# A change to a kernel

A Trainium2 kernel in raw Bass. Each change is traced through the code before it is run; then its result is given, and at the end why.

## The inputs

From the reference program:

~~~python
D_MODEL = 1024
BATCH = 1
SEQ = 256
DEPTH = 2
MEM_LEN = 256
EPS = 1e-6
GLA_HEADS = 4
GLA_DV = 96
GLA_DK = 48
GLA_QK = GLA_HEADS * GLA_DK
GLA_WIDTH = GLA_HEADS * GLA_DV
GLA_GATE_RANK = 16
GLA_TAU = 16.0
GLA_CHUNK = 64
CONV_WIDTH = 256
CONV_K = 3
MLA_HEADS = 6
MLA_NOPE = 64
MLA_ROPE = 32
MLA_V = 64
MLA_Q_RANK = 256
MLA_KV_RANK = 256
MLA_WIDTH = MLA_HEADS * MLA_V
ROPE_BASE = 10000.0
Q_BLOCK = 128
D_MIX = GLA_WIDTH + CONV_WIDTH + MLA_WIDTH
MEM_HEADS = 4
MEM_HEAD_DIM = 128
MEM_INNER = MEM_HEADS * MEM_HEAD_DIM
IN_SPLITS = (GLA_QK, GLA_QK, GLA_WIDTH, GLA_GATE_RANK, GLA_WIDTH,
             CONV_WIDTH, CONV_WIDTH, CONV_WIDTH, CONV_WIDTH,
             MLA_Q_RANK, MLA_KV_RANK, MLA_ROPE, MLA_WIDTH)
IN_WIDTH = sum(IN_SPLITS)
N_A_LAYERS = DEPTH // 2
N_B_LAYERS = DEPTH - N_A_LAYERS
D_FF = 2816
RMS_EPS = 1e-6
S5_GROUP_CH = 16
S5_GROUPS = D_MODEL // S5_GROUP_CH
S5_STATE = 64
DT_MIN = 0.001
DT_MAX = 0.1
N_HEADS = 16
HEAD_DIM = D_MODEL // N_HEADS
def setup_inputs(seed=0):
    out = dict(first_inputs(seed))
    for name, value in second_inputs(seed + 1).items():
        if name != "x":
            out[name + "_2"] = value
    return out
def setup_inputs(seed=0):
    import zlib
    import numpy as np
    out = dict(_drawn_inputs(seed))
    spreads = {}
    factors = {'gla_b_gate': 8.0,
     'gla_norm': 4.701,
     'mla_q_norm': 8.0,
     'mla_kv_norm': 8.0,
     'norm_xattn': 8.0,
     'norm_mem': 8.0,
     'ffn1_norm_2': 4.89,
     'mix_norm_2': 6.037,
     'ffn2_norm_2': 5.372,
     's5_a_re_2': 64.0,
     's5_a_im_2': 2.713,
     's5_log_dt_2': 2.806,
     's5_b_re_2': 3.773,
     's5_b_im_2': 3.841,
     's5_c_re_2': 3.835,
     's5_c_im_2': 3.807,
     'kv_norm_2': 8.0,
     'k_norm_cmp_2': 31.417,
     'k_norm_slc_2': 8.0,
     'k_norm_win_2': 8.0,
     'cmp_pos_k_2': 8.0,
     'q_norm_2': 8.0,
     'cmp_pos_v_2': 8.0}
    for name, (base, spread) in spreads.items():
        noise = np.random.default_rng([zlib.crc32(name.encode()), seed]).standard_normal(out[name].shape)
        drawn = base * np.exp(spread * noise) if base else spread * noise
        out[name] = __import__('jax').numpy.asarray(drawn.astype(out[name].dtype))
    for name, factor in factors.items():
        out[name] = (out[name] * factor).astype(out[name].dtype)
    return out
~~~

## The kernel

This version passes the check below. Parts that the changes do not touch are left out, as marked.

~~~python
import math
from contextlib import ExitStack
import numpy as np
import concourse.bass as bass
from concourse import mybir
F32 = mybir.dt.float32
F32R = mybir.dt.float32r
I32 = mybir.dt.int32
U8 = mybir.dt.uint8
ALU = mybir.AluOpType
ACT = mybir.ActivationFunctionType
AX = mybir.AxisListType
P = 128
SEQ, D, DEPTH = 256, 1024, 2
# ... lines 15 to 40 left out
NJ = GROUPS // 2
# ... lines 42 to 51 left out
RING = 6
UNIT = 1024
MAGIC = 12582912.0
# ... lines 55 to 64 left out
def bc(ap, axis, n):
    a = [list(x) for x in ap.ap]
    a.insert(axis, [0, n])
    return bass.AP(tensor=ap.tensor, offset=ap.offset, ap=a)
class Book:
# ... lines 70 to 75 left out
    def done(self, sem, *labels, frees=()):
        n = self.count[sem] = self.count.get(sem, 0) + 1
        for x in labels:
            assert x not in self.seen, x
            self.seen[x] = (sem, n)
        for bank in frees:
            self.new_frees.setdefault(bank, []).append((sem, n))
        return self.sems[sem], 1
    def when(self, label):
        if not self.final:
            return self.sems["weights_used"], 1
        sem, n = self.values[label]
        return self.sems[sem], n
# ... lines 89 to 93 left out
def build(nc, book, d, out, bias_rows):
    ctx = ExitStack()
    done, when = book.done, book.when
    with ctx:
# ... lines 98 to 117 left out
        arena = sb("arena", [P, ARENA])
# ... lines 119 to 201 left out
        def sem(name):
            sems[name] = ctx.enter_context(nc.semaphore(name))
            return sems[name]
        w_landed = [sem(f"weights_landed{i}") for i in range(RING)]
        hi_ready, lo_ready, used = sem("weights_hi"), sem("weights_lo"), sem("weights_used")
        silu_done, hid_done, ftp_done, fhi_done, flo_done = (
            sem("ffn_silu"), sem("ffn_hidden"), sem("ffn_turned"), sem("ffn_hidden_hi"), sem("ffn_hidden_lo"))
        for e in ("pe", "act", "dve", "pool"):
            for s in ("setup", "lift", "norm", "acc", "gla", "conv", "mla", "softmax", "mem", "s5", "nsa", "cmp"):
                sem(f"{s}_{e}")
        loads = {}
        def load_sem(name):
            loads[name] = sem(f"load_{name}")
# ... lines 215 to 264 left out
        def hi_parts(act, end):
            for u in range(conv_next["act"], min(end, N_UNITS)):
                s = u % RING
                act.wait_ge(w_landed[s], 32 * (u // RING + 1))
                if u >= RING:
                    act.wait_ge(used, u - RING + 1)
                nc.scalar.activation(w_hi[:, s, 0:size(u)], w_raw[:, s, 0:size(u)], ACT.Copy).then_inc(hi_ready, 1)
            conv_next["act"] = max(end, conv_next["act"])
        def lo_parts(dve, end):
            for u in range(conv_next["dve"], min(end, N_UNITS)):
                s = u % RING
                dve.wait_ge(hi_ready, u + 1)
                nc.vector.tensor_tensor(w_lo[:, s, 0:size(u)], w_raw[:, s, 0:size(u)],
                                        w_hi[:, s, 0:size(u)].bitcast(F32), ALU.subtract).then_inc(lo_ready, 1)
            conv_next["dve"] = max(end, conv_next["dve"])
# ... lines 280 to 296 left out
        def pe_chunk(pe, name, x_first=0, lifted=None, after={}, tiles_last=False, tiles_first=None):
            first, n_units, n = chunks[name]
            banks = [take(pe, "A", f"{name}.t{t}") for t in range(T)]
            k, kts = x_first, sum(units[u][1] for u in range(first, first + n_units))
            for u in range(first, first + n_units):
                s = u % RING
                pe.wait_ge(lo_ready, u + 1)
                n_in, final = units[u][1], u == first + n_units - 1
                order = [(i, t) for i in range(n_in) for t in range(T)]
                if tiles_last and final or tiles_first and u == first:
                    order.sort(key=lambda x: x[1])
                for i, t in order:
                    if tiles_first and u == first and i == 0:
                        pe.wait_ge(*when(f"{tiles_first}{t}"))
                    if lifted and t == 0:
                        pe.wait_ge(*when(f"{lifted}.lo{k + i - x_first}"))
                    xh, xl = x_hi[:, k + i, t * P:(t + 1) * P], x_lo[:, k + i, t * P:(t + 1) * P]
                    whi, wlo = w_hi[:, s, i * n:(i + 1) * n], w_lo[:, s, i * n:(i + 1) * n]
                    o = psum[:, banks[t], 0:n]
                    nc.tensor.matmul(o, xh, whi, start=(k + i == x_first), stop=False)
                    nc.tensor.matmul(o, xh, wlo, start=False, stop=False)
                    last = nc.tensor.matmul(o, xl, whi, start=False, stop=(k + i == x_first + kts - 1))
                    if i == n_in - 1 and t == T - 1:
                        last.then_inc(used, 1)
                    elif final and tiles_last and i == n_in - 1:
                        last.then_inc(*done("acc_pe", f"{name}.full{t}"))
                    if t == T - 1 and k + i + 1 - x_first in after and not (final and tiles_last):
                        after[k + i + 1 - x_first]()
                k += n_in
        def chunk_start(name):
            return chunks[name][0]
        def chunk_end(name):
            return chunks[name][0] + chunks[name][1]
# ... lines 330 to 339 left out
        def act_lift(act, tag, n, g, first=0, pairs=None):
# ... lines 341 to 348 left out
        def dve_lift(dve, tag, n, g, first=0, pairs=None):
# ... lines 350 to 404 left out
        def dve_residual(dve, tag, names, before={}):
# ... lines 406 to 498 left out
        def pe_attend(pe, tag, jobs, pv, between={}):
# ... lines 500 to 513 left out
        def act_attend(act, tag, jobs, between={}):
            n = len(jobs)
            m = AHEAD
            for j in range(m):
                act_exp(act, tag, j, jobs[j])
            for j in range(n):
                if j + m < n:
                    act_exp(act, tag, j + m, jobs[j + m])
                if j in between:
                    between[j]()
                act_turned(act, tag, j, jobs[j])
        def dve_attend(dve, tag, jobs, between={}):
# ... lines 526 to 548 left out
        def mem_jobs(l):
            jobs = []
            for t in range(T):
                for a in range(MEM_H // 2):
                    jobs.append(dict(
                        nk=SEQ, scale=mem_scale[:, l, 0, t:t + 1], minus=mem_scale[:, l, 1, t:t + 1], gate=None,
                        q=[xqT[:, 2 * a + i, t * P:(t + 1) * P] for i in range(2)],
                        k=[mem_kT[:, 2 * a + i, :] for i in range(2)],
                        late=None, bias=None, slots=slots_first, ready=[f"mem{l}.qT1"], a=a, t=t))
            return jobs
# ... lines 559 to 566 left out
        def sp_setup(sp):
            sp.dma_start(mix[:, :, :], d["mem"][0].rearrange("(t p) n -> p t n", p=P)).then_inc(loads["x"], 16)
# ... lines 569 to 603 left out
        def layer_rows(eng, l):
            if l:
                eng.wait_ge(*when("gla0.o_gain1"))
                eng.wait_ge(*when("conv0.w2"))
                eng.wait_ge(*when("gla0.z"))
                eng.wait_ge(*when("gla0.gz"))
            s = loads[f"layer{l}"]
            eng.dma_start(bgate[:, :], rows(d["gla_b_gate"][l])).then_inc(s, 16)
            eng.dma_start(gnorm[:, :], rows(d["gla_norm"][l])).then_inc(s, 16)
            eng.dma_start(wconv[:, :, :], rows(d["conv_w"][l])).then_inc(s, 16)
            eng.dma_start(wgate[0:GLA_RANK, :], d["gla_w_gate"][l]).then_inc(s, 16)
# ... lines 615 to 646 left out
        def pool_zero(pool, l):
            if l:
                pool.wait_ge(*when(f"mla{l - 1}.sm.pv5"))
            for b, x in ((la, "la"), (qd, "qd"), (ki, "ki"), (ke, "ke"), (am, "am"), (qdz[0], "q0"), (qdz[1], "q1")):
                if l and x == "q0":
                    pool.wait_ge(*when(f"mem{l - 1}.sm.pv3"))
# ... lines 653 to 724 left out
        def heads_out(eng, who, tag, dst, n, width, label, scale=None):
            for a in range(n // 2):
                eng.wait_ge(*when(f"{tag}.headed{a}"))
# ... lines 728 to 733 left out
        def act_mem_kv(act, l):
            if l == 0:
# ... lines 736 to 742 left out
                act.wait_ge(*when("mem.rstd"))
# ... lines 744 to 916 left out
        def dve_gla_e(dve, l, between={}):
# ... lines 918 to 970 left out
        def pool_gla_out(pool, l):
# ... lines 972 to 977 left out
            nc.gpsimd.tensor_tensor(g8, g8, bc(gnorm, 1, 8), ALU.mult).then_inc(*done("gla_pool", f"gla{l}.o_gain1"))
# ... lines 979 to 1056 left out
        def dve_mla_up(dve, l):
# ... lines 1058 to 1060 left out
            def rotate(tag, x1, x2, shape, o1, o2, ready):
# ... lines 1062 to 1075 left out
                nc.vector.tensor_tensor(o1, f[0], f[1], ALU.subtract).then_inc(*done("mla_dve", f"{tag}.o0"))
                nc.vector.tensor_tensor(o2, f[2], f[3], ALU.add).then_inc(*done("mla_dve", f"{tag}.o1"))
# ... lines 1078 to 1104 left out
        def dve_mla_gate(dve, l, t):
            dve.wait_ge(*when(f"mla{l}.sm.r{3 * t + 2}"))
            g = cols("mgate", t).rearrange("p (a k) -> p a k", a=MLA_H)
            nc.vector.tensor_tensor(g, g, bc(mla_r[:, t], 2, MLA_V), ALU.mult).then_inc(*done("mla_dve", f"mla{l}.gate{t}"))
        def dve_mla_out(dve, l):
            a = GLA_W + CW
            dve_mla_gate(dve, l, 1)
            for t in range(T):
                dve.wait_ge(*when(f"mla{l}.gate{t}"))
                dve.wait_ge(*when(f"mla{l}.sm.pv{3 * t + 2}"))
# ... lines 1115 to 1170 left out
        def dve_mixer(dve, l):
# ... lines 1172 to 1193 left out
            dve_attend(dve, f"mla{l}.sm", mla_jobs(l), between={4: lambda: dve_mla_gate(dve, l, 0)})
            dve_lift(dve, f"mixo{l}", KT, None, pairs=[0])
            lo_parts(dve, chunk_start(f"out{l}.0") + 1)
# ... lines 1197 to 1200 left out
            lo_parts(dve, chunk_start(f"out{l}.0") + RING)
            def lift_mem():
                for f in range(2):
                    lo_parts(dve, chunk_start(f"out{l}.1") + f + 2 + RING)
                    dve_lift(dve, f"memq{l}", KT, gcol[f"norm_xattn{l}"], pairs=[f])
            dve_residual(dve, f"mixr{l}", [f"out{l}.0", f"out{l}.1"], before={1: lift_mem})
        def pe_mem(pe, l):
            jobs = mem_jobs(l)
            banks = {}
            pe_chunk(pe, f"wq{l}.0", lifted=f"memq{l}", tiles_last=True,
                     after={2: lambda: pe_lift(pe, f"memq{l}", nat(h), KT, h_ready(f"mixr{l}"), pairs=[2, 3])})
            pe_heads(pe, f"mem{l}.q", lambda t, i: xq_nat[:, t, i * P:(i + 1) * P], MEM_H, P, [f"wq{l}.q1"])
            def pv(pe, j):
                job = jobs[j]
                t = job["t"]
                if job["a"] == 0:
                    banks[t] = take(pe, "A", f"mem{l}.o{t}")
# ... lines 1218 to 1224 left out
            pe_attend(pe, f"mem{l}.sm", jobs, pv)
            if l == DEPTH - 1:
                for c in range(2):
                    pe_chunk(pe, f"wo{l}.{c}", tiles_first=None if c else f"mem{l}.olo")
            else:
                pe_chunk(pe, f"wo{l}.0", tiles_first=f"mem{l}.olo", after={2: lambda: pe_mem_lift(pe, l + 1, [2, 3])})
                pe_chunk(pe, f"wo{l}.1", after={2: lambda: pe_mem_lift(pe, l + 1, [0]), 4: lambda: pe_mem_lift(pe, l + 1, [1])})
        def act_mem(act, l):
            act_lift(act, f"memq{l}", KT, gcol[f"norm_xattn{l}"], pairs=[2, 3])
            hi_parts(act, chunks[f"wq{l}.0"][0] + RING)
            act_norm(act, f"norm_x{l}", 12 + 4 * l, [f"mixr{l}.h11"], [f"mla{l}.ckv.sq1"])
            name = f"wq{l}.0"
            hi_parts(act, chunk_end(name))
            for t in range(T):
                if t < T - 1:
                    act.wait_ge(*when(f"{name}.full{t}"))
                else:
                    act.wait_ge(used, chunk_end(name))
                nc.scalar.activation(xq_nat[:, t, :], bank(f"{name}.t{t}"), ACT.Copy
                                     ).then_inc(*done("acc_act", f"wq{l}.q{t}", frees=(f"{name}.t{t}",)))
# ... lines 1245 to 1252 stand in the diff
                                     ).then_inc(*done("mem_act", f"mem{l}.ohi{t}"))
            if l == DEPTH - 1:
                act_s5_params_2(act)
            else:
                hi_parts(act, chunk_end(f"wo{l}.0") + RING - 1)
                act_lift(act, f"memx{l + 1}", KT, gcol[f"norm_mem{l + 1}"], pairs=[2, 3])
                hi_parts(act, chunk_start(f"wo{l}.1") + 1 + RING)
                act_lift(act, f"memx{l + 1}", KT, gcol[f"norm_mem{l + 1}"], pairs=[0, 1])
            hi_parts(act, chunk_end(f"wo{l}.1") + RING - 1)
        def dve_mem(dve, l):
            dve_lift(dve, f"memq{l}", KT, gcol[f"norm_xattn{l}"], pairs=[2, 3])
            lo_parts(dve, chunks[f"wq{l}.0"][0] + RING)
            dve_norm(dve, f"norm_x{l}", 12 + 4 * l)
            dve.wait_ge(*when(f"norm_x{l}.rstd"))
            for i in range(2):
                nc.vector.tensor_scalar(mem_scale[:, l, i], rstd[:, 12 + 4 * l:14 + 4 * l], (-1) ** i * MEM_D ** -0.5, None, ALU.mult
                                        ).then_inc(*done("norm_dve", f"mem_scale{l}.{i}"))
# ... lines 1270 to 1276 stand in the diff
                                        x_hi[:, 0:MEM_H, t * P:(t + 1) * P].bitcast(F32), ALU.subtract
                                        ).then_inc(*done("mem_dve", f"mem{l}.olo{t}", frees=(f"mem{l}.o{t}",)))
            if l == DEPTH - 1:
                lo_parts(dve, chunk_end(f"wo{l}.0"))
                dve_s5_reciprocal(dve)
                dve_residual(dve, f"mem{l}", [f"wo{l}.0", f"wo{l}.1"])
            else:
# ... lines 1284 to 1286 left out
                def lift_rest():
                    lo_parts(dve, chunk_start(f"wo{l}.1") + 1 + RING)
                    dve_lift(dve, f"memx{l + 1}", KT, gcol[f"norm_mem{l + 1}"], pairs=[0, 1])
                dve_residual(dve, f"mem{l}", [f"wo{l}.0", f"wo{l}.1"], before={0: lift_first, 1: lift_rest})
# ... lines 1291 to 1340 left out
        def pe_ffn(pe, f, lifted=0, hooks={}, next_lift=None):
# ... lines 1342 to 1444 left out
        def act_ffn(act, f, first=None, early=None, lifted=0, hooks={}, next_weights=True):
            u0 = ffn_first[f]
            i = RI_FFN[f]
            act_lift(act, f"ffx{f}", KT, ffn_gain(f), pairs=range(lifted, KT // 2))
            hi_parts(act, u0 + RING)
            if lifted < 4:
# ... lines 1451 to 1466 left out
            def hi_step(c, k):
                s = (u0 + 4 + k) % RING
                turns = (u0 + 4 + k) // RING
                act.wait_ge(w_landed[s], c * 32 + 32 * (turns + 1))
                act.wait_ge(used, c * 6 + (u0 - 1 + k))
                nc.scalar.activation(w_hi[:, s, :], w_raw[:, s, :], ACT.Copy).then_inc(hi_ready, 1)
            def body(c, hooks={}):
                for k in range(6):
# ... lines 1475 to 1479 left out
                    if hooks and (c, k) in hooks:
                        hooks[c, k]()
            if first:
                first()
            hi_parts(act, u0 + 9)
            silu(0)
            hi_parts(act, u0 + 10)
            if early:
                early()
            loop_from = after_hooks(hooks, 0)
            for c in range(1, loop_from):
                body(c, hooks)
                if c in hooks:
                    hooks[c]()
# ... lines 1494 to 1497 left out
            ahead = lambda n: v + (n if next_weights else 8)
            hi_parts(act, v + 8)
            hidden_hi(NFC - 1)
            hi_parts(act, ahead(9))
            silu(NFC - 1)
# ... lines 1503 to 1509 stand in the diff
            lo_parts(dve, u0 + RING)
            if lifted < 4:
                dve_norm(dve, f"ffn{f}", i)
                dve.wait_ge(*when(f"ffn{f}.rstd"))
# ... lines 1514 to 1523 left out
            def hidden_lo(c, hi=f_hi, lo=f_lo):
                dve.wait_ge(fhi_done, c + 11 * f)
                nc.vector.tensor_tensor(lo[:, :, :], psum[:, 6, :].rearrange("p (a k) -> p a k", a=2),
                                        hi[:, :, :].bitcast(F32), ALU.subtract).then_inc(flo_done, 1)
            def lo_step(c, k):
                s = (u0 + 4 + k) % RING
                dve.wait_ge(hi_ready, c * 6 + (u0 + 5 + k))
                nc.vector.tensor_tensor(w_lo[:, s, :], w_raw[:, s, :], w_hi[:, s, :].bitcast(F32), ALU.subtract
                                        ).then_inc(lo_ready, 1)
            def body(c, hooks={}):
                for k in range(6):
# ... lines 1535 to 1539 left out
                    if hooks and (c, k) in hooks:
                        hooks[c, k]()
# ... lines 1542 to 1546 left out
            if early:
                early()
            loop_from = after_hooks(hooks, 0)
            for c in range(1, loop_from):
                body(c, hooks)
                if c in hooks:
                    hooks[c]()
# ... lines 1554 to 1556 left out
            v = u0 + 4 + 6 * (NFC - 2)
            conv_next["dve"] = v + 6
            ahead = lambda n: v + (n if next_weights else 8)
            lo_parts(dve, v + 8)
# ... lines 1561 to 1566 stand in the diff
            for n in range(2):
                for t in range(T):
                    hv = h[:, t, 512 * n:512 * n + 512]
                    fr = [f"ff{f}.acc{FF_ACC[2 * t + n]}"]
                    if t == 0 and n == 0:
                        fr += [f"ff{f}.in0", f"ff{f}.in1", f"ff{f}.turn"]
                    if t == 1 and n == 1:
                        if next_lift:
                            next_lift()
# ... lines 1576 to 1578 left out
                    nc.vector.scalar_tensor_tensor(hv, psum[:, FF_ACC[2 * t + n], :], 0.5, hv, ALU.mult, ALU.add
# ... lines 1580 to 1586 left out
        NC4 = SEQ // L4
        HJ = NJ // 2
# ... lines 1589 to 1591 left out
        s5_cos = area("s5_cos", NJ // 4, 4 * NC4)
        s5_sT = area("s5_sT", 6, NJ)
        s5_sin = area("s5_sin", NJ // 4, 4 * NC4, at=areas["sm_p"][0])
# ... lines 1595 to 1609 left out
        t_iota = area("t_iota", NC4, at=sum(areas["s5_cos"]) - NC4)
# ... lines 1611 to 1614 left out
        coef = area("coef", 2, 4 * NC4, at=0)
# ... lines 1616 to 1619 left out
        uT = [u_by_s[:, k // 4, :, (k % 4) * NC4:(k % 4 + 1) * NC4] for k in range(KT)]
        u4 = [[u_by_j[:, k // 4, j, (k % 4) * NC4:(k % 4 + 1) * NC4] for j in range(4)] for k in range(KT)]
# ... lines 1622 to 1638 left out
        def pool_s5(pool):
# ... lines 1640 to 1647 left out
            def step(ins, label):
                ins.then_inc(*done("s5_pool", label))
# ... lines 1650 to 1664 left out
            def rotate(tag, out_re, out_im, x_re, x_im, y_re, y_im, shape, sign):
                t0, t1 = [s5_tmp[:, i].rearrange("p (j h) -> p j h", h=shape) for i in range(2)]
                for i, (o, a, b, f) in enumerate(((out_re, x_re, x_im, ALU.subtract if sign > 0 else ALU.add),
                                                  (out_im, x_im, x_re, ALU.add if sign > 0 else ALU.subtract))):
                    nc.gpsimd.tensor_tensor(t0, a, y_re, ALU.mult).then_inc(*done("s5_pool", f"{tag}.a{i}"))
# ... lines 1670 to 1672 left out
            rotate("s5.bbar", bbar[0], bbar[1], b_nat[:, 0], b_nat[:, 1],
                   bc(s5_sT[:, 2], 2, GCH), bc(s5_sT[:, 3], 2, GCH), GCH, 1)
            for h2 in range(2):
                js = slice(HJ * h2, HJ * h2 + HJ)
                ar, ai = bc(s5_sT[:, 4, js], 2, 2 * GCH), bc(s5_sT[:, 5, js], 2, 2 * GCH)
# ... lines 1678 to 1680 left out
                for i in range(2):
                    nc.gpsimd.memset(pads[h2][i], 0.0).then_inc(*done("s5_pool", f"s5.pad0{h2}{i}"))
                pool.wait_ge(*when(f"s5.pad0{h2}1"))
                for i in range(2):
                    for g in range(2):
                        r = slice(64 * g, 64 * g + 64)
                        step(nc.gpsimd.tensor_copy(pads[h2][i][r, :, L4 - 1, GCH * g:GCH * g + GCH], bbar[i][r, js]), f"s5.padb{h2}{i}{g}")
# ... lines 1688 to 1701 left out
            pool.dma_start(bias_rows[:, 0:SHIFTED], bc(bias_r[0:NH, 0:SKEW + 1], 1, SHIFTED)).then_inc(loads["bias_out"], 16)
# ... lines 1703 to 1705 left out
            for r in range(L4):
                for h2 in range(2):
                    js = slice(HJ * h2, HJ * h2 + HJ)
                    ar, ai = bc(s5_sT[:, 4, js], 2, 2 * GCH), bc(s5_sT[:, 5, js], 2, 2 * GCH)
                    o = [s5_D[:, js, i, 2 * GCH * r:2 * GCH * (r + 1)] for i in range(2)]
                    x = [s5_D[:, js, i, 2 * GCH * (r - 1):2 * GCH * r] if r else c_base[i][:, js] for i in range(2)]
                    rotate(f"s5.D{r}{h2}", o[0], o[1], x[0], x[1], ar, ai, 2 * GCH, -1)
                if r == 1:
# ... lines 1714 to 1719 stand in the diff
            pool.wait_ge(*when("s5n.sq1"))
            nc.gpsimd.memset(coef, 0.0).then_inc(*done("s5_pool", "s5.coef0"))
            for a in range(2):
                move_u(pool, a, POOL_MOVES, "s5v")
            for q in range(KT):
                m, x = turned[q % 2], states[q % 2]
                pool.wait_ge(*when(f"s5.z{q}.1"))
                for i, tab in enumerate((s5_cos, s5_sin)):
                    nc.gpsimd.tensor_tensor(m[:, i], m[:, 1], bc(tab[:, q], 1, 2), ALU.mult).then_inc(*done("s5_pool", f"s5.p{q}.{i}"))
# ... lines 1729 to 1731 left out
                for i in range(2):
                    a, b = [m[:, c, i if c == 0 else 1 - i].rearrange("p (a c) -> p a c", a=4)[:, :, 0:NC4 - 1] for c in range(2)]
                    nc.gpsimd.tensor_tensor(x[:, i, :, 1:NC4], a, b, ALU.add if i else ALU.subtract
                                            ).then_inc(*done("s5_pool", f"s5.x{q}.{i}"))
# ... lines 1736 to 1739 left out
        def pool_y_lo(pool, k):
            pool.wait_ge(*when(f"s5.hi{k}"))
            nc.gpsimd.tensor_tensor(x_lo[:, k, :], y_gelu[k], x_hi[:, k, :].bitcast(F32), ALU.subtract
                                    ).then_inc(*done("s5_pool", f"s5.lo{k}"))
# ... lines 1744 to 1755 left out
        def act_s5_params_3(act):
            act.wait_ge(*when("s5.turned"))
            nc.scalar.activation(s5_sT, bank("s5.parb")[:, 0:6 * NJ].rearrange("p (a k) -> p a k", a=6), ACT.Copy
# ... lines 1759 to 1761 left out
        def pool_s5_params(pool, part):
            def step(ins, label):
                ins.then_inc(*done("s5_pool", label))
# ... lines 1765 to 1768 left out
            dt = bc(s5_dt[0:NJ, 0:2], 2, STATE)
# ... lines 1770 to 1784 left out
            else:
# ... lines 1786 to 1789 left out
                step(v.tensor_scalar(c1, r[14], 1.0, None, ALU.subtract), "s5.abm")
                step(v.tensor_tensor(r[10], c1, a_re, ALU.mult), "s5.z0")
                step(v.tensor_tensor(r[11], s1, a_im, ALU.mult), "s5.z1")
                step(v.tensor_tensor(r[10], r[10], r[11], ALU.add), "s5.z2")
# ... lines 1794 to 1796 left out
                step(v.tensor_tensor(r[10], r[10], r[11], ALU.subtract), "s5.z5")
                step(v.tensor_tensor(r[13], r[10], r[9], ALU.mult), "s5.z_im")
        def dve_s5_reciprocal(dve):
            dve.wait_ge(*when("s5.d2"))
            nc.vector.reciprocal(s5_par[0:NJ, 9], s5_par[0:NJ, 12]).then_inc(*done("s5_dve", "s5.d3"))
        def pe_s5_params(pe):
# ... lines 1803 to 1805 left out
            for i, r in enumerate((15, 8, 12, 13, 14, 6)):
# ... lines 1807 to 1836 left out
        def pe_s5_g(pe, h2):
# ... lines 1838 to 1840 left out
            for f in range(HJ // 4):
                for i in range(2):
                    for c in range(4):
                        jj = HJ * h2 + 4 * f + c
# ... lines 1845 to 1862 stand in the diff
        def pe_s5_gturn(pe, h2):
            pe.wait_ge(*when(f"s5.Gr{h2}"))
            free_bank(pe, SPARE, f"s5.gt{h2}")
            for f in range(HJ // 4):
                last = nc.tensor.transpose(psum[:, SPARE, f * P:(f + 1) * P], g_rows[h2][:, f * P:(f + 1) * P], ident[:])
            last.then_inc(*done("s5_pe", f"s5.Gt{h2}"))
        def dve_s5_zero(dve):
            dve.wait_ge(*when("s5.Gt1"))
            nc.vector.memset(s5_T[:, HJ:NJ], 0.0).then_inc(*done("s5_dve", "s5.T1_zero"))
        def act_s5_g(act, h2):
# ... lines 1873 to 1875 left out
            js = slice(HJ * h2, HJ * h2 + HJ)
            moves = ((3, 0, 0, P), (2, 0, 32, 32), (2, 32, 64, 32), (2, 64, 96, 32), (1, 0, 64, 64), (0, 0, 96, 32))
            for n, (r, to, frm, size) in enumerate(moves):
                last = n == len(moves) - 1
                nc.scalar.activation(s5_T[to:to + size, js, r], g[frm:frm + size], ACT.Copy
                                     ).then_inc(*done("s5_act", f"s5.T{h2}" if last else f"s5.T{h2}.{n}",
                                                      frees=((f"s5.gt{h2}",) if last else ())))
        def s5_hooks(params, c, e, g, gturn):
            hooks = {(1, 0): params}
            for n in range(4):
                hooks[1, n + 1] = lambda n=n: c(n)
            for h2, slots in enumerate((S5_E0, S5_E1)):
                for n, x in enumerate(slots):
                    hooks[x] = lambda n=n + h2 * (HJ // 2): e(n)
                hooks[S5_G[h2]] = lambda h2=h2: g(h2)
                hooks[S5_GT[h2]] = lambda h2=h2: gturn(h2)
# ... lines 1892 to 1898 stand in the diff
        BY_HALF = (0, 2, 1, 3)
        def pe_s5(pe):
            for f in (2, 3):
                pe_s5_lift(pe, f)
# ... lines 1903 to 1908 left out
            def drive(q):
# ... lines 1910 to 1913 left out
                for i in range(2):
                    for j in range(4):
                        last = nc.tensor.matmul(psum[:, b, i * 256 + j * NC4:i * 256 + (j + 1) * NC4], s5_E[:, 4 * q + j, i, :], u4[q][j],
                                                start=True, stop=True)
                last.then_inc(*done("s5_pe", f"s5.bu{q}"))
            def y_turn(q):
                pe.wait_ge(*when(f"s5.yc{q}"))
                b = take(pe, "A", f"s5.ytb{q}")
                for r in range(L4):
                    for x in range(2):
                        half = slice(NC4 * x, NC4 * x + NC4)
                        last = nc.tensor.matmul(psum[half, b, r * NC4:(r + 1) * NC4], y_chunk[q][half, r * NC4:(r + 1) * NC4],
# ... lines 1926 to 1929 left out
            for q in range(KT):
                b = take(pe, "A", f"s5.yb{q}")
                y = [psum[NC4 * x:NC4 * x + NC4, b, 0:256].rearrange("p (r a k) -> p r a k", r=L4, a=2) for x in range(2)]
# ... lines 1933 to 1942 left out
                if q + 2 < KT:
                    drive(q + 2)
                if q >= 1:
                    y_turn(q - 1)
# ... lines 1947 to 1954 stand in the diff
            b = take(pe, "T", f"s5.ynb{f}")
            for t in range(T):
                for c in range(2):
                    last = nc.tensor.transpose(psum[:, b, (2 * t + c) * P:(2 * t + c + 1) * P],
                                               y_gelu[2 * f + c][:, t * P:(t + 1) * P], ident[:])
            last.then_inc(*done("s5_pe", f"s5.ynt{f}"))
# ... lines 1961 to 1964 left out
            act.wait_ge(*when(f"s5.gelu{k}"))
            nc.scalar.activation(x_hi[:, k, :], y_gelu[k], ACT.Copy).then_inc(*done("s5_act", f"s5.hi{k}"))
        def act_y_nat(act, f):
            act.wait_ge(*when(f"s5.ynt{f}"))
# ... lines 1969 to 1974 stand in the diff
            act.wait_ge(*when("s5.abs"))
            nc.scalar.activation(k, k, ACT.Sin, scale=-TWO_PI, bias=half_pi).then_inc(*done("s5_act", "s5.cos"))
            nc.scalar.activation(t, t, ACT.Sin, scale=TWO_PI).then_inc(*done("s5_act", "s5.sin"))
            act_root_table(act, "s5n", ["final.table"])
            act_norm(act, "s5n", 60, lambda t: f"ff0.h1{t}", ["s5.D31.o1"])
            def coefficients(q):
# ... lines 1981 to 1984 left out
                nc.scalar.activation(coef[:, q % 2].rearrange("p (a c) -> p a c", a=4)[:, :, 1:NC4], bc(s5_sT[:, 0, 4 * q:4 * q + 4], 2, NC4 - 1),
# ... lines 1986 to 1989 left out
            for q in range(KT):
                if q == KT - 1:
                    hi_parts(act, chunk_start("glu.0") + 2)
# ... lines 1993 to 1996 left out
                if q >= 1:
                    act_y(act, q - 1)
                if q >= 4 and q % 2 == 0:
                    act_y_nat(act, q // 2 - 2)
# ... lines 2001 to 2006 stand in the diff
                hi_parts(act, chunk_end(name) + RING - 1)
                if c:
                    act_lift(act, "ffx1", KT, ffn_gain(1), pairs=[0])
                act.wait_ge(used, chunk_end(name))
# ... lines 2011 to 2016 left out
        def dve_s5(dve):
            dve_norm(dve, "s5n", 60)
            dve.wait_ge(*when("s5n.rstd"))
            for t in range(T):
                nc.vector.tensor_scalar(s5_diag[:, t], ident[:], rstd[:, 60 + t:61 + t], None, ALU.mult).then_inc(*done("s5_dve", f"s5.diag{t}"))
            dve.wait_ge(*when("s5.row"))
            nc.vector.tensor_copy(s5_rows, bank("s5.rowb")[:, 0:SEQ]).then_inc(*done("s5_dve", "s5.rows", frees=("s5.rowb",)))
            dve.wait_ge(*when("s5.rows"))
            dve.wait_ge(lo_ready, ffn_first[0] + 66)
            for f in range(KT // 2):
                dve.wait_ge(*when(f"s5x.turned{f}"))
                for c in range(2):
                    k = 2 * f + c
                    nc.vector.scalar_tensor_tensor(uT[k].rearrange("p s c -> p c s"),
                                                   bank(f"s5x.turn{f}")[:, c * SEQ:(c + 1) * SEQ].rearrange("p (c s) -> p c s", s=L4),
                                                   gcol["mix_norm0"][:, k:k + 1], s5_rows.rearrange("p (c s) -> p c s", s=L4), ALU.mult, ALU.mult
                                                   ).then_inc(*done("s5_dve", f"s5.uT{k}", frees=((f"s5x.turn{f}",) if c else ())))
            def products(q):
# ... lines 2035 to 2040 left out
                for i, tab in enumerate((s5_cos, s5_sin)):
                    nc.vector.tensor_tensor(turned[q % 2][:, i], bu, bc(tab[:, q], 1, 2), ALU.mult
                                            ).then_inc(*done("s5_dve", f"s5.m{q}.{i}", frees=((f"s5.bu{q}",) if i else ())))
            products(0)
            for q in range(KT):
                m = turned[q % 2]
                dve.wait_ge(*when(f"s5.m{q}.1"))
                nc.vector.tensor_tensor(m[:, 0, 0], m[:, 0, 0], m[:, 1, 1], ALU.add).then_inc(*done("s5_dve", f"s5.w{q}.0"))
                nc.vector.tensor_tensor(m[:, 0, 1], m[:, 0, 1], m[:, 1, 0], ALU.subtract).then_inc(*done("s5_dve", f"s5.w{q}.1"))
                dve.wait_ge(*when(f"s5.coef{q + 1}"))
                for i in range(2):
                    dve.wait_ge(*when(f"s5.w{q}.1"))
                    nc.vector.tensor_tensor_scan(m[:, 1, i], coef[:, q % 2], m[:, 0, i], 0.0, ALU.mult, ALU.add
                                                 ).then_inc(*done("s5_dve", f"s5.z{q}.{i}"))
# ... lines 2055 to 2059 left out
            lo_parts(dve, chunk_start("glu.0") + 2)
            dve_y(dve, KT - 1)
            lo_parts(dve, chunk_start("glu.0") + 4)
            for c in range(2):
# ... lines 2064 to 2067 left out
                for t in range(T):
# ... lines 2069 to 2072 left out
                    for i in range(2):
                        xi = x[:, 256 * i:256 * i + 256]
                        nc.vector.tensor_tensor(xi, xi, y_nat[2 * c + i][:, t], ALU.mult
                                                ).then_inc(*done("s5_dve", f"s5.gy{c}{t}" if i else f"s5.gy{c}{t}0"))
                    dve.wait_ge(*when(f"s5.gy{c}{t}"))
                    nc.vector.tensor_tensor(hv, hv, x, ALU.add).then_inc(*done("s5_dve", f"s5.h{c}{t}"))
        def dve_y(dve, k):
            dve.wait_ge(*when(f"s5.yt{k}"))
            y = bank(f"s5.ytb{k}")[:, 0:SEQ].rearrange("p (s c) -> p s c", s=L4)
            nc.vector.scalar_tensor_tensor(uT[k], uT[k], gcol["d_skip"][:, k:k + 1], y, ALU.mult, ALU.add
                                           ).then_inc(*done("s5_dve", f"s5.pre{k}", frees=(f"s5.ytb{k}",)))
# ... lines 2084 to 2087 left out
        def move_u(eng, a, moves, load="s5u"):
            eng.wait_ge(*when(f"s5.uT{4 * a + 3}"))
# ... lines 2090 to 2316 left out
        def dve_kv_first(dve):
# ... lines 2318 to 2320 left out
            nc.vector.tensor_reduce(ssq[:, RI_K:RI_K + 16], ksq, AX.X, ALU.add).then_inc(*done("nsa_dve", "nsa.kss"))
# ... lines 2322 to 2399 left out
        def act_nsa(act):
# ... lines 2401 to 2429 left out
            for t in range(T):
                act.wait_ge(*when(f"nsa.sm.pv{16 * t + 15}"))
# ... lines 2432 to 2438 left out
        def dve_nsa(dve):
# ... lines 2440 to 2446 left out
            for c in range(2):
# ... lines 2448 to 2451 left out
                nc.vector.tensor_reduce(ss[:, :, 8 * c:8 * c + 8], sc, AX.X, ALU.add).then_inc(*done("nsa_dve", f"nsa.qss{c}"))
# ... lines 2453 to 2466 left out
            for t in range(T):
# ... lines 2468 to 2471 left out
                nc.vector.scalar_tensor_tensor(x, bank(f"cmp.scores{t}")[:, 0:256].rearrange("p (a c) -> p a c", a=NH)[:, :, 0:n],
                                               HD ** -0.5, BT[:, :, first:first + CMP_STRIDE * (n - 1) + 1:CMP_STRIDE],
                                               ALU.mult, ALU.add).then_inc(*done("cmp_dve", f"cmp.x{t}", frees=(f"cmp.scores{t}",)))
# ... lines 2475 to 2477 left out
                nc.vector.tensor_tensor(x, x, bc(cm[:, 2 * t], 2, n), ALU.subtract).then_inc(*done("cmp_dve", f"cmp.sub{t}"))
# ... lines 2479 to 2519 left out
        def _(sp):
# ... lines 2521 to 2527 left out
            sp.dma_start(mix[:, :, :], d["mem"][0].rearrange("(t p) n -> p t n", p=P)).then_inc(loads["x"], 16)
# ... lines 2529 to 2545 left out
        def _(pool):
# ... lines 2547 to 2557 left out
            pool_attend(pool, "nsa.sm", nsa_jobs())
        @block.tensor
        def _(pe):
# ... lines 2561 to 2565 left out
            pe_ffn(pe, 0, hooks=s5_hooks(lambda: pe_s5_params(pe), lambda n: pe_s5_c(pe, n), lambda n: pe_s5_e(pe, n), lambda n: pe_s5_g(pe, n), lambda n: pe_s5_gturn(pe, n)),
                   next_lift=lambda f: pe_s5_lift(pe, f))
            pe_s5(pe)
            pe_ffn(pe, 1, lifted=2, next_lift=lambda f: pe_lift(pe, "kvx", nat(h), KT, h_ready("ff1"), pairs=[f]))
            pe_kv(pe)
            pe_ffn(pe, 2, lifted=4, hooks={0: lambda: [pe_kv_hidden(pe), pe_kv_keys(pe)],
                                           1: lambda: pe_kv_out(pe), 2: lambda: pe_kv_last(pe)},
                   next_lift=lambda f: pe_lift(pe, "qx", nat(h), KT, h_ready("ff2"), pairs=[f]))
            pe_nsa(pe)
            pe_ffn(pe, 3, lifted=2)
        @block.scalar
        def _(act):
# ... lines 2578 to 2585 left out
            act_ffn(act, 0, hooks=s5_hooks(lambda: act_s5_params_3(act), lambda n: act_s5_c(act, n), lambda n: act_s5_e(act, n), lambda n: act_s5_gout(act, n), lambda n: act_s5_g(act, n)), next_weights=False)
            act_s5(act)
            act_ffn(act, 1, lifted=2)
            act_kv(act)
            act_ffn(act, 2, first=lambda: act_root(act, "nsa.k", RI_K, 16),
                    early=lambda: [act_kv_hidden(act), act_kv_keys(act)], lifted=4,
                    hooks={1: lambda: act_kv_out(act), 2: lambda: act_kv_last(act)})
            act_nsa(act)
            act_ffn(act, 3, lifted=2)
        @block.vector
        def _(dve):
            for l in range(DEPTH):
                dve_mem_kv(dve, l)
                if l == 0:
                    dve_rope_tables(dve)
# ... lines 2601 to 2607 stand in the diff
            dve_ffn(dve, 2, first=lambda: dve_kv_first(dve), lifted=4, hooks={1: lambda: dve_kv_rest(dve)},
                    next_lift=lambda: dve_lift(dve, "qx", KT, gcol["mix_norm1"], pairs=[0]))
            dve_nsa(dve)
            dve_ffn(dve, 3, lifted=2)
# ... lines 2612 to 2629 left out
~~~

## The check

Each version is built for the chip and then run in the instruction-level simulator with its race detector on. The run must end, and the outputs must be finite and agree with the reference within bounds. A version can fail by a data race, a semaphore race, a deadlock, NaN or inf, wrong values, a read of memory that it has not written, or a refusal by the build. The simulator fills memory that was never written with NaN and refuses most reads of bytes that still belong to an earlier tile. The race detector takes semaphore waits and drains, with what follows from them, as order. Queue order serves between TensorE's matmuls and transposes, except in the row-tile case below; on another engine it does not order a compute instruction's write after an earlier compute instruction's read, whatever the distance. It also counts as data races, when nothing orders them, two engines on one PSUM bank and 32-partition quadrant, reads included; two matmuls from different row tiles of one tiling mode into one bank and quadrant; and two Pool instructions in which different Q7 cores both read or both write the same 16 partitions, the cores being counted from each operand's start partition. A wait on an engine's compute instruction covers its earlier compute instructions. Most reads of SBUF or PSUM bytes last written under another tensor's name are refused, padding included.

## Change 1, to the kernel above

~~~diff
--- before.py
+++ after.py
@@ -1245,8 +1245,8 @@
             heads_out(act, "act", f"mem{l}.q", xqT, MEM_H, P, f"mem{l}.qT")
             if l == DEPTH - 1:
                 act_s5_params(act)
-            hi_parts(act, chunk_end(name) + 2)
-            act_attend(act, f"mem{l}.sm", mem_jobs(l), between={2: lambda: hi_parts(act, chunk_end(name) + RING - 1)})
+            act_attend(act, f"mem{l}.sm", mem_jobs(l),
+                       between={1: lambda: hi_parts(act, chunk_end(name) + 1), 2: lambda: hi_parts(act, chunk_end(name) + 2)})
             for t in range(T):
                 act.wait_ge(*when(f"mem{l}.sm.pv{2 * t + 1}"))
                 nc.scalar.activation(x_hi[:, 0:MEM_H, t * P:(t + 1) * P], bank(f"mem{l}.o{t}").rearrange("p (a k) -> p a k", a=MEM_H), ACT.Copy
@@ -1270,7 +1270,7 @@
             dve.wait_ge(*when(f"mem_scale{l}.1"))
             lo_parts(dve, chunk_end(f"wq{l}.0"))
             dve_attend(dve, f"mem{l}.sm", mem_jobs(l),
-                       between={j: lambda n=n: lo_parts(dve, chunk_end(f"wq{l}.0") + n) for j, n in ((0, 1), (2, 2), (3, RING - 1))})
+                       between={j: lambda n=n: lo_parts(dve, chunk_end(f"wq{l}.0") + n) for j, n in ((2, 1), (3, 2))})
             for t in range(T):
                 dve.wait_ge(*when(f"mem{l}.ohi{t}"))
                 nc.vector.tensor_tensor(x_lo[:, 0:MEM_H, t * P:(t + 1) * P], bank(f"mem{l}.o{t}").rearrange("p (a k) -> p a k", a=MEM_H),
@@ -1503,7 +1503,7 @@
             hi_parts(act, ahead(10))
             hidden_hi(NFC, f_hi_last)
             hi_parts(act, ahead(12))
-        def dve_ffn(dve, f, first=None, early=None, lifted=0, hooks={}, next_lift=None, next_weights=True):
+        def dve_ffn(dve, f, first=None, early=None, lifted=0, hooks={}, next_lift=None, next_weights=True, in_tail=None):
             u0 = ffn_first[f]
             i = RI_FFN[f]
             dve_lift(dve, f"ffx{f}", KT, ffn_gain(f), pairs=range(lifted, KT // 2))
@@ -1561,6 +1561,8 @@
             hidden_lo(NFC - 1)
             lo_parts(dve, ahead(9))
             hidden(NFC - 1)
+            if in_tail:
+                in_tail()
             lo_parts(dve, ahead(10))
             hidden_lo(NFC, f_hi_last, f_lo_last)
             lo_parts(dve, ahead(12))
@@ -1714,6 +1716,7 @@
                     pool.wait_ge(*when("s5.Gt1"))
                     step(nc.gpsimd.iota(t_iota, pattern=[[1, NC4]], base=0, channel_multiplier=0,
                                         allow_small_or_imprecise_dtypes=True), "s5.iota")
+            s5_angles(pool, nc.gpsimd, "s5_pool", 3)
             pool.wait_ge(*when("ff0.o00"))
             for i in range(2):
                 nc.gpsimd.memset(states[i][:, :, :, 0:1], 0.0).then_inc(*done("s5_pool", f"s5.x0{i}"))
@@ -1845,18 +1848,17 @@
                         last = nc.tensor.matmul(psum[32 * c:32 * c + 32, SPARE, f * P:(f + 1) * P], s5_C[:, i, 32 * jj:32 * jj + 32],
                                                 pads[h2][i][:, 4 * f + c].rearrange("p s h -> p (s h)"), start=(i == 0), stop=(i == 1))
             last.then_inc(*done("s5_pe", f"s5.G{h2}"))
-        def dve_s5_angles(dve, n):
+        def s5_angles(eng, ops, sem, n):
             js, c = slice(8 * n, 8 * n + 8), slice(2 * n, 2 * n + 2)
             t = s5_sin[:, c].rearrange("p q n -> p (q n)")
             k = s5_cos[:, c].rearrange("p q n -> p (q n)")
-            if n == 0:
-                dve.wait_ge(*when("s5.iota"))
-            nc.vector.tensor_tensor(t.rearrange("p (j c) -> p j c", j=8), bc(s5_sT[:, 1, js], 2, NC4), bc(t_iota, 1, 8), ALU.mult
-                                    ).then_inc(*done("s5_dve", f"s5.turns{n}"))
-            dve.wait_ge(*when(f"s5.turns{n}"))
-            nc.vector.tensor_scalar(k, t, MAGIC, MAGIC, ALU.add, ALU.subtract).then_inc(*done("s5_dve", f"s5.round{n}"))
-            dve.wait_ge(*when(f"s5.round{n}"))
-            nc.vector.tensor_tensor(t, t, k, ALU.subtract).then_inc(*done("s5_dve", f"s5.frac{n}"))
+            eng.wait_ge(*when("s5.iota"))
+            ops.tensor_tensor(t.rearrange("p (j c) -> p j c", j=8), bc(s5_sT[:, 1, js], 2, NC4), bc(t_iota, 1, 8), ALU.mult
+                              ).then_inc(*done(sem, f"s5.turns{n}"))
+            eng.wait_ge(*when(f"s5.turns{n}"))
+            ops.tensor_scalar(k, t, MAGIC, MAGIC, ALU.add, ALU.subtract).then_inc(*done(sem, f"s5.round{n}"))
+            eng.wait_ge(*when(f"s5.round{n}"))
+            ops.tensor_tensor(t, t, k, ALU.subtract).then_inc(*done(sem, f"s5.frac{n}"))
         def act_s5_gout(act, h2):
             act.wait_ge(*when(f"s5.G{h2}"))
             nc.scalar.activation(g_rows[h2], bank(f"s5.gb{h2}"), ACT.Copy).then_inc(*done("s5_act", f"s5.Gr{h2}", frees=(f"s5.gb{h2}",)))
@@ -1892,7 +1894,6 @@
             return hooks
         S5_E0 = [(4, k) for k in range(6)] + [(5, 0), (5, 1)]
         S5_E1 = [(6, k) for k in range(2, 6)] + [(7, k) for k in range(4)]
-        S5_ANGLES = [(8, 5), (9, 1), (9, 3), (9, 5)]
         S5_G, S5_GT = ((5, 2), (7, 4)), ((5, 4), (8, 0))
         def pe_s5_lift(pe, f):
             pe_lift(pe, "s5x", nat(h), KT, h_ready("ff0"), pairs=[f])
@@ -1947,8 +1948,7 @@
                 if q % 2 and q >= 3:
                     pe_y_nat(pe, q // 2 - 1)
             y_turn(KT - 1)
-            pe_chunk(pe, "glu.0", lifted="s5")
-            pe_y_nat(pe, 3)
+            pe_chunk(pe, "glu.0", lifted="s5", after={7: lambda: pe_y_nat(pe, 3)})
             pe_chunk(pe, "glu.1", after={6: lambda: pe_ffn_lift(pe, 1, [0]), 8: lambda: pe_ffn_lift(pe, 1, [1])})
         def pe_y_nat(pe, f):
             pe.wait_ge(*when(f"s5.gelu{2 * f + 1}"))
@@ -1969,6 +1969,7 @@
             nc.scalar.activation(y_nat[f], bank(f"s5.ynb{f}").rearrange("p (t n) -> p t n", t=T), ACT.Copy
                                  ).then_inc(*done("s5_act", f"s5.yn{f}", frees=(f"s5.ynb{f}",)))
         def act_s5(act):
+            act.wait_ge(*when("s5.frac2"))
             act.wait_ge(*when("s5.frac3"))
             t, k = s5_sin.rearrange("p q n -> p (q n)"), s5_cos.rearrange("p q n -> p (q n)")
             nc.scalar.activation(k, t, ACT.Abs).then_inc(*done("s5_act", "s5.abs"))
@@ -2001,6 +2002,7 @@
             hi_parts(act, chunk_start("glu.0") + 4)
             act_y(act, KT - 1)
             act_y_nat(act, 2)
+            hi_parts(act, chunk_start("glu.1") + 2)
             act_y_nat(act, 3)
             for c in range(2):
                 name = f"glu.{c}"
@@ -2601,7 +2603,7 @@
                 dve_mixer(dve, l)
                 dve_mem(dve, l)
             dve_final(dve)
-            dve_ffn(dve, 0, hooks={S5_GT[1]: lambda: dve_s5_zero(dve), **{x: lambda n=n: dve_s5_angles(dve, n) for n, x in enumerate(S5_ANGLES)}}, next_weights=False)
+            dve_ffn(dve, 0, hooks={S5_GT[1]: lambda: dve_s5_zero(dve)}, in_tail=lambda: [s5_angles(dve, nc.vector, "s5_dve", n) for n in range(3)], next_weights=False)
             dve_s5(dve)
             dve_ffn(dve, 1, lifted=2, next_lift=lambda: dve_lift(dve, "kvx", KT, gcol["kv_norm"], pairs=[0]))
             dve_kv(dve)
~~~

### Trace

1. The diff, hunk by hunk.
 - `act_mem`: `hi_parts(E + 2)` before attention is dropped (E = `chunk_end(wq)`). Hooks become {1: E+1, 2: E+2} instead of {2: E+RING-1}. Touches `w_hi`, `hi_ready`.
 - `dve_mem`: hooks become {2: E+1, 3: E+2} instead of E+1, E+2, E+5. Touches `w_lo`, `lo_ready`.
 - `dve_ffn`: new `in_tail`, called after `hidden(NFC - 1)`.
 - `pool_s5`: `s5_angles(pool, nc.gpsimd, "s5_pool", 3)` after the D loop.
 - `dve_s5_angles` becomes `s5_angles(eng, ops, sem, n)`; every n waits `s5.iota`. Touches `s5_sin`, `s5_cos`, `t_iota`, `s5_sT`.
 - `S5_ANGLES` goes.
 - `pe_s5`: `pe_y_nat(pe, 3)` moves inside `glu.0` through `after={7: ...}`.
 - `act_s5`: an added wait on `s5.frac2`.
 - `act_s5`: an added `hi_parts(chunk_start("glu.1") + 2)` before `act_y_nat(act, 3)`.
 - `dve_ffn(0)`: angle hooks go; `in_tail` runs n = 0, 1, 2.

2. Weight conversions in attention. `wq` has 8 K-tiles of 512 columns; with UNIT = 1024 that is 2 K-tiles a unit, so 4 units. `hi_parts(act, chunks["wq"][0] + RING)` reaches E - 4 + 6 = E + 2, so both new hooks convert nothing, and the same holds for DVE's `lo_parts(chunks["wq"][0] + RING)`. Units E and E+1 are all of `wo.0` (512 inputs, 4 K-tiles, 2 units). Does `wo.1`, units E+2 and E+3, still get converted? For l = 0 `lift_rest` reaches `chunk_start(wo.1) + 1 + RING` = E + 9 on DVE, and Activation reaches E + 7 after attention. For unit E+6, Activation needs `used` ≥ E+1, which the first unit of `wo.0` gives. That layer closes.

3. For l = 1, Activation converts through `chunk_end(wo.1) + RING - 1` after `act_s5_params_2`. DVE runs `lo_parts(chunk_end(wo.0))` = E + 2, a no-op, then the reciprocal, then `dve_residual`. The old hook had reached E + 5 and so covered `wo.1`. Whether `dve_residual` converts its own chunks is in left-out lines. This stays open and no finding rests on it.

4. The DVE tail. NFC = 2816/256 = 11, v = u0 + 4 + 54 = u0 + 58, and with `next_weights=False` every `ahead(n)` is u0 + 66, so the conversions around `in_tail` do nothing new. Could the `s5.iota` wait hang DVE? Pool issues the iota at r = 1 after `s5.Gt1`, and PE produces that at hook (8, 0), before the tail at chunk 10. Pool's `ff0.o00` wait comes later than both iota and its angle block. No cycle appears in these lines.

5. The angle block's legality on Pool: `tensor_tensor` and `tensor_scalar` on SBUF operands (`s5_sT`, `t_iota`, `s5_sin`, `s5_cos`), no PSUM. Its three operations wait for one another through `turns3` and `round3`. The core-to-core caveat for Pool is met by these waits. `act_s5` waits both `frac2` (the last DVE part, covering 0 and 1) and `frac3` before reading all of both tables. The consumer side closes.

6. Memory behind the four angle blocks. NJ = 32 (GROUPS = 1024/16 = 64, halved), and L4 = 4 from the D loop's last label `s5.D31`, so NC4 = 64. `s5_cos = area("s5_cos", NJ // 4, 4 * NC4)` is 8 x 256 = 2048 columns. `t_iota = area("t_iota", NC4, at=sum(areas["s5_cos"]) - NC4)`: `areas[...]` holds start and length (`areas["sm_p"][0]` is used as a start), so `t_iota` is the final 64 columns of `s5_cos`, offsets 1984 to 2047.

7. Which part writes there? For n, `c = slice(2 * n, 2 * n + 2)`, so `k` covers offsets 512n to 512n + 511: n = 0: 0-511; n = 1: 512-1023; n = 2: 1024-1535; n = 3: 1536-2047. Only `s5.round3`, the `tensor_scalar` into `k`, overwrites `t_iota`. Before the change all parts ran on DVE with n = 3 last, and the wait on `s5.turns3` covered the earlier DVE reads of `t_iota`. Now `s5.round3` is on Pool and `s5.turns0`, `s5.turns1`, `s5.turns2` read `bc(t_iota, 1, 8)` on DVE.

8. Question: does anything order Pool's `round3` after DVE's `turns2`? Pool waits `s5.iota`, then `s5.turns3`, both its own increments on `s5_pool`. Before it, the D loop's rotates for r = 2 and 3 follow the iota; their printed labels are Pool's own. After the block Pool waits `ff0.o00`, too late. The only printed waits on DVE's angle labels are `s5.turns{n}` and `s5.round{n}` inside DVE's own calls, and `s5.frac2` in `act_s5`. In the other direction DVE does not hold back for Pool beyond `s5.iota`. DVE's reads sit in the FFN's tail after `hidden(NFC - 1)`, with no link to Pool. The Trainium skill's architecture page describes engines as separate instruction streams tied only by semaphores. So a write of `s5_cos[1984:2048]` on Pool and three reads of the same bytes on DVE are unordered. If Pool is early, DVE also multiplies by rounded turns instead of 0..63.

9. Remaining places. `after={7: ...}` fires at K-tile 6, unit 3, and `pe_y_nat(3)` waits `s5.gelu7`, produced in `act_y(KT - 1)` before any wait on `glu.0` completion. The added `hi_parts` reaches unit `glu.0` start + 5, needing `used` ≥ start, which means only units before `glu.0`; no circle. The glu changes close.

10. Weighing: the open point in step 3 depends on unseen lines. The `t_iota` overlap is shown in printed code and is unordered on every schedule, so the forecast is a data race in SBUF between Pool's `s5.round3` and DVE's `s5.turns0..2`; any wrong angles would be its consequence.

Verdict before the run: it fails with a data race (chance of passing: 5 in 100).

### Result

The version failed with a data race.

~~~text
RaceCondition: Single-core race (core 0)
READ(arena) without proper synchronization with prior op WRITE(arena) which is Pool instruction #260, but this READ is only synchronized with Pool instructions through #234.
Prior Instruction I-1680 :  PL TensorScalarPtr wait:S[s5_pool]>=176 out=[dt.float32@arena_set+25088:[[25792, 128], [1, 512]]] in=[dt.float32@arena_set+2560:[[25792, 128], [1, 512]], 12582912, 12582912] op0=AluOpType.add reverse0=False op1=AluOpType.subtract reverse1=False apply_transpose=False is_tensor_scalar_addr=False is_scalar_tensor_tensor=False is_tensor_tensor_scan=False negate_second_output=False  update:S[s5_pool]++1
Current Instruction I-11491 : DVE TensorTensor wait:S[s5_pool]>=151 out=[dt.float32@arena_set+1024:[[25792, 128], [1, 512]]] in=[dt.float32@arena_set+25632:[[25792, 128], [1, 8], [0, 64]], dt.float32@arena_set+25536:[[25792, 128], [0, 8], [1, 64]]] op=AluOpType.mult  update:S[s5_dve]++1
~~~

## Trying a fix

Steps 7 and 8 found this. Pool #260, `s5.round3`, writes 25088 to 25599; `t_iota` starts at 25536 and is read by DVE I-11491, `s5.turns0`. Its wait, `s5_pool` >= 151, is `s5.iota`. Pool's rounding must wait for `s5.turns2`, the last DVE read.

~~~diff
--- before.py
+++ after.py
@@ -1857,4 +1857,6 @@
                               ).then_inc(*done(sem, f"s5.turns{n}"))
             eng.wait_ge(*when(f"s5.turns{n}"))
+            if n == 3:
+                eng.wait_ge(*when("s5.turns2"))
             ops.tensor_scalar(k, t, MAGIC, MAGIC, ALU.add, ALU.subtract).then_inc(*done(sem, f"s5.round{n}"))
             eng.wait_ge(*when(f"s5.round{n}"))
~~~

The wait on `s5.turns2` covers DVE's earlier reads too, so all three precede the overwrite. Pool now pauses until DVE's tail, which needs only the earlier `s5.iota` from Pool in printed lines; Pool's next wait, `ff0.o00`, is later still, so a deadlock is unlikely. Buffers and increment counts stay the same. The remaining risk is a hidden fault in the left-out lines or in the untested `glu` changes. Chance of passing: 86 in 100.

The patched version passed the check.

The run confirms that waiting for `s5.turns2` orders the overwrite and closes no cycle; it was not run on a chip. This cures the fault. It gives up the overlap of Pool's rounding for n = 3 with DVE's three products, while `s5.turns3` may still run early. The forecast's "Pool's next wait, `ff0.o00`" is wrong: Pool first waits for its own `s5.round3`. The `glu` hunks passed only together with the rest.

## Why change 1 failed

The deciding rule comes from the check: semaphore waits, with what follows from them, give order between engines, and a wait on an engine's compute instruction covers its earlier compute instructions. In the kernel before the change all four calls ran on DVE with n = 3 last, so its wait on `s5.turns3` protected the earlier reads. The Trainium skill's architecture page calls unsynced concurrent access to the same memory a real hazard. The message names Pool's write as the prior instruction, so in that run the DVE read came after the overwrite; the run ended at the race and shows no output values.

The trace in hindsight. Steps 6 to 8 decided it, and they hold. The message's columns for the block and for `t_iota` differ by 448, as offsets 1536 and 1984 do. Step 3's doubt about `wo.1` for l = 1 rested on left-out lines of `dve_residual`; the patched version keeps that code and passes in the simulator, which settles it there. The no-cycle findings of steps 4 and 9 also stand in the patched version, with Pool's added wait in place.

To carry over. When one of several like calls moves to another engine, look for a buffer laid over the tail of a shared table, and check that the call that overwrites it is ordered after every reader left on the old engine; a wait on the last of them is enough.
